# A change to a kernel

A Trainium2 kernel in raw Bass. Each change is traced through the code before it is run; then its result is given, and at the end why.

## The inputs

From the reference program:

~~~python
D_MODEL = 1024
BATCH = 1
SEQ = 128
DEPTH = 2
DEC_BATCH = 1
DEC_SEQ = 1024
PAST_LEN = 128
GRID_W = 64
EPS = 1e-6
N_BRANCH = 3
FN_WIDTH = D_MODEL // 4
FN_GROUPS = 4
POOL_WINDOWS = (2, 4, 8, 16)
POOL_WIDTH = D_MODEL // 4
POOL_GC = POOL_WIDTH // len(POOL_WINDOWS)
N_HEADS = 8
QK_NOPE = D_MODEL // 16
QK_ROPE = D_MODEL // 32
V_DIM = D_MODEL // 16
Q_RANK = D_MODEL // 4
KV_RANK = D_MODEL // 8
ATT_WIDTH = N_HEADS * V_DIM
ROPE_THETA = 10000.0
Q_BLOCK = 128
IN_SIZES = (FN_WIDTH, FN_WIDTH, POOL_WIDTH, POOL_WIDTH, Q_RANK, KV_RANK, QK_ROPE, ATT_WIDTH, N_BRANCH * D_MODEL)
IN_WIDTH = sum(IN_SIZES)
kernel_name = "hybrid_fourier_pool_mla_diffusion_step"
_drawn_inputs = setup_inputs
def setup_inputs(seed: int = 0) -> dict:
    key = jax.random.key(seed)
    ks = jax.random.split(key, 24)
    f32 = jnp.float32
    def nrm(k, shape, s):
        return jax.random.normal(k, shape, f32) * s
    return {
        'x_prompt': nrm(ks[0], (BATCH, SEQ, D_MODEL), 1.0),
        'x_sample': nrm(ks[1], (DEC_BATCH, DEC_SEQ, D_MODEL), 1.0),
        'cache_ckv': nrm(ks[2], (DEC_BATCH, DEPTH, PAST_LEN, KV_RANK), 1.0),
        'cache_krope': nrm(ks[3], (DEC_BATCH, DEPTH, PAST_LEN, QK_ROPE), 1.0),
        'c': nrm(ks[4], (DEC_BATCH, D_MODEL), 1.0),
        'c_ctx': nrm(ks[5], (D_MODEL,), 1.0),
        'norm_g': 1.0 + nrm(ks[6], (DEPTH, D_MODEL), 0.02),
        'w_mod': nrm(ks[7], (DEPTH, D_MODEL, 3 * D_MODEL), 0.5 * D_MODEL ** -0.5),
        'b_mod': nrm(ks[8], (DEPTH, 3 * D_MODEL), 0.01),
        'w_in': nrm(ks[9], (DEPTH, D_MODEL, IN_WIDTH), D_MODEL ** -0.5),
        'pool_w': nrm(ks[10], (DEPTH, len(POOL_WINDOWS), POOL_GC, POOL_GC), POOL_GC ** -0.5),
        'pool_scale': 1.0 + nrm(ks[11], (DEPTH, POOL_WIDTH), 0.02),
        'q_norm_g': 1.0 + nrm(ks[12], (DEPTH, Q_RANK), 0.02),
        'w_q_up': nrm(ks[13], (DEPTH, Q_RANK, N_HEADS * (QK_NOPE + QK_ROPE)), Q_RANK ** -0.5),
        'kv_norm_g': 1.0 + nrm(ks[14], (DEPTH, KV_RANK), 0.02),
        'w_kv_up': nrm(ks[15], (DEPTH, KV_RANK, N_HEADS * (QK_NOPE + V_DIM)), KV_RANK ** -0.5),
        'w_br_a': nrm(ks[16], (DEPTH, FN_WIDTH, D_MODEL), FN_WIDTH ** -0.5),
        'w_br_b': nrm(ks[17], (DEPTH, POOL_WIDTH, D_MODEL), POOL_WIDTH ** -0.5),
        'w_br_c': nrm(ks[18], (DEPTH, ATT_WIDTH, D_MODEL), ATT_WIDTH ** -0.5),
        'w_out': nrm(ks[19], (DEPTH, D_MODEL, D_MODEL), D_MODEL ** -0.5),
        'final_norm_g': 1.0 + nrm(ks[20], (D_MODEL,), 0.02),
    }
def setup_inputs(seed=0):
    import zlib
    import numpy as np
    out = dict(_drawn_inputs(seed))
    spreads = {}
    factors = {'cache_ckv': 8.0,
     'cache_krope': 8.0,
     'norm_g': 2.944,
     'b_mod': 3.979,
     'pool_scale': 8.0,
     'q_norm_g': 8.0,
     'w_q_up': 2.746,
     'kv_norm_g': 2.918,
     'final_norm_g': 2.947}
    for name, (base, spread) in spreads.items():
        noise = np.random.default_rng([zlib.crc32(name.encode()), seed]).standard_normal(out[name].shape)
        drawn = base * np.exp(spread * noise) if base else spread * noise
        out[name] = __import__('jax').numpy.asarray(drawn.astype(out[name].dtype))
    for name, factor in factors.items():
        out[name] = (out[name] * factor).astype(out[name].dtype)
    return out
~~~

## The kernel

This version passes the check below. Parts that the changes do not touch are left out, as marked.

~~~python
import numpy as np
from concourse import mybir
from concourse.alu_op_type import AluOpType as ALU
F32 = mybir.dt.float32
F32R = mybir.dt.float32r
ACT = mybir.ActivationFunctionType
AX = mybir.AxisListType
P = 128
D = 1024
DEPTH = 2
SEQ = 128
LAT = 1024
PAST = 128
TOK = LAT + SEQ
TT = TOK // P
KF = D // P
CH = 384
NCH = TOK // CH
CT = CH // P
HEADS = 8
NOPE, ROPE, VDIM = 64, 32, 64
QR, KVR = 256, 128
# ... lines 23 to 27 left out
COL_AIN, COL_AZ, COL_BIN, COL_BZ, COL_Q, COL_KV, COL_CZ, COL_G = 0, 256, 512, 768, 1024, 1280, 1440, 1952
# ... lines 29 to 34 left out
KVW = 224
def make_tables():
# ... lines 37 to 71 left out
    q_scale = np.zeros((P, TOK))
# ... lines 73 to 86 left out
def bank_plan():
    phases = []
    def add(layer, name, first, banks, count):
        phases.append(((layer, name), first, banks, count))
# ... lines 91 to 94 left out
    for l in range(DEPTH):
# ... lines 96 to 101 left out
        add(l, "pool", 0, 6, 6)
        add(l, "attn", 6, 2, len(attention_items()))
        add(l, "score", 0, 5, HEADS * (3 * TT - 2))
        add(l, "mixed", 5, 1, HEADS * GROUPS)
# ... lines 106 to 115 stand in the diff
    used = [0] * 8
    plan = {}
    for key, first, banks, count in phases:
        plan[key] = (first, banks, [used[first + i] for i in range(banks)])
# ... lines 120 to 132 stand in the diff
K_CHUNKS = ((0, 512), (512, 1024), (1024, 1280))
def parts(m):
    return 1 if m % TT == 8 else 3
def score_item(m, c):
    h, j = divmod(m, TT)
# ... lines 138 to 158 left out
VALUE_PARTS = ((0, 9), (9, 10))
# ... lines 160 to 186 left out
def hybrid_step(nc, x_prompt, x_sample, cache_ckv, cache_krope, c, c_ctx, norm_g, w_mod, b_mod, w_in,
# ... lines 188 to 191 left out
    class Region:
        def __init__(self, start, size):
            self.at, self.end = start, start + size
        def put(self, name, shape, dt=F32):
            t = nc.alloc_sbuf_tensor_at(name, [P] + shape, dt, offset=self.at)
            self.at += (4 * int(np.prod(shape)) + 31) // 32 * 32
            assert self.at <= self.end, name
            return t
    SZ_BR, SZ_RAW, SZ_XY, SZ_R2, SZ_WS, SZ_S = 36864, 16384, 73728, 36864, 16384, 17408
    at = base
    starts = {}
    for name, size in (("br", SZ_BR), ("ws", SZ_WS), ("raw", SZ_RAW), ("xy", SZ_XY), ("r2", SZ_R2), ("s", SZ_S)):
        starts[name] = (at, size)
        at += size
    def region(name):
# ... lines 207 to 213 stand in the diff
    r = Region(rope_at, 3072)
    rinvT = r.put("sum_inv_rows", [2, 2 * P])
    mixed_out = r.put("mixed_out", [2 * P])
    r = Region(rope_at, 3072)
    mod_sums = r.put("mod_sums", [2, 2, P])
# ... lines 219 to 225 stand in the diff
    silu_c = const.put("silu_c", [KF, 2])
    ssq = const.put("ssq", [CT])
    root = const.put("root", [CT])
    rinv = const.put("rinv", [CT])
    lat_ssq = const.put("lat_ssq", [2 * TT])
    lat_root = const.put("lat_root", [2 * TT])
    lat_rinv = const.put("lat_rinv", [2 * TT])
    negmax = const.put("negmax", [2])
    partmax = const.put("partmax", [2, 4])
# ... lines 235 to 246 stand in the diff
    r = region("xy")
    XH = r.put("xn_high", [KF, TOK], F32R)
    XL = r.put("xn_low", [KF, TOK], F32R)
    r = region("xy")
    qhatT = r.put("qhatT", [2, TOK])
    V = r.put("values", [KS, HEADS * VDIM])
# ... lines 253 to 260 left out
    H = region("r2").put("rows", [TT, D])
    Y = region("r2").put("merged", [KF, TOK])
# ... lines 263 to 269 left out
    r = region("r2")
    PT = r.put("probsT", [2, 2, 9, 2 * P], F32R)
    ws = region("ws").put("split_ws", [2, 2, KF, P], F32R)
    r = region("ws")
    dft_sd = r.put("dft_sd", [8, 256])
    U = r.put("dft_u", [8, 256])
    r = region("ws")
# ... lines 277 to 286 stand in the diff
    ckvT = r.put("ckvT", [KEYS])
# ... lines 288 to 298 stand in the diff
    PS = nc.alloc_psum_tensor("ps", [P, 8, 512], F32)
    sems = {}
    def S(name):
        if name not in sems:
            sems[name] = nc.alloc_semaphore(name)
        return sems[name]
    bank_full = [S(f"bank_full{b}") for b in range(8)]
    bank_free = [S(f"bank_free{b}") for b in range(8)]
# ... lines 307 to 312 left out
    def pe_takes(pe, l, phase, n):
        b, use = item(l, phase, n)
        if use:
            pe.wait_ge(bank_free[b], use)
        return b
    def filled(eng, l, phase, n):
        b, use = item(l, phase, n)
        eng.wait_ge(bank_full[b], use + 1)
        return b
    def read_out(eng, l, phase, n):
        b, use = item(l, phase, n)
        eng.wait_ge(bank_free[b], use + 1)
    units = []
    unit_at = {}
    def unit(key, srcs, split, release):
        unit_at[key] = len(units)
# ... lines 329 to 332 left out
    def split_unit(key, srcs, dest, release):
        nonlocal n_split
        unit(key, srcs, n_split, None)
        split_plan.append((unit_at[key], dest, last_in.get(dest)))
        last_in[dest] = release
        n_split += 1
    def wcols(w, l, c0, width=P):
        return w[l].rearrange("(k p) n -> p k n", p=P)[:, :, c0:c0 + width]
    for m in range(16):
        unit(("mod", 0, m), [(0, KF, wcols(w_mod, 0, m * P))], None, (0, "mod", m))
    for l in range(DEPTH):
        for u, (c0, width) in enumerate(TOK_UNITS):
            split_unit(("tok", l, u), [(0, KF, wcols(w_in, l, c0, width))], 2 + u if u < 2 else 4 + u,
                       (l, "tok", (TT if u < 2 else 2 * TT) - 1))
        last_in[0] = (l, "tok", 2 * TT - 1)
# ... lines 348 to 360 stand in the diff
    arrivals = [0] * 4
    arrived_at = []
    for n, (srcs, _, _) in enumerate(units):
# ... lines 364 to 372 left out
    split_k = {key: split_no[n] for key, n in unit_at.items() if n in split_no}
# ... lines 374 to 385 left out
    def load_units(sp, lo, hi):
        for n in range(lo, hi):
            srcs = units[n][0]
            if n >= 4:
                _, k, release = units[n - 4]
                if k is not None:
                    sp.wait_ge(S("split_low"), k + 1)
                elif len(release) == 1:
                    sp.wait_ge(S("mod_sum"), release[0])
                else:
# ... lines 396 to 404 stand in the diff
        eng.wait_ge(S("xn_low_even"), (n + 1) // 2)
        if n // 2:
            eng.wait_ge(S("xn_low_odd"), n // 2)
    Y_PIECES = [(ch, j) for ch in range(NCH) for j in range(KF - 1)] + [(ch, KF - 1) for ch in range(NCH)]
    def y_low_done(eng, l, ch):
        eng.wait_ge(S("y_low_even"), 4 * (l * NCH + ch + 1))
        eng.wait_ge(S("y_low_odd"), 4 * NCH * l + 3 * NCH + ch + 1)
# ... lines 412 to 416 left out
    def _(sp):
        sp.dma_start(ident[:], tab["ident"]).then_inc(S("ident_in"), 16)
        for row, src in ((0, b_mod[0].rearrange("(r p) -> r p", p=P)), (24, b_mod[1].rearrange("(r p) -> r p", p=P)),
# ... lines 420 to 423 left out
            sp.dma_start(vec_rows[row:row + src.shape[0], :], src).then_inc(S("vec_in"), 16)
# ... lines 425 to 432 left out
        for dst, src in ((q_scale, "q_scale"), (edge, "edge"), (pool_mat, "vec_zero")):
            sp.dma_start(dst[:], tab[src]).then_inc(S("const_in"), 16)
# ... lines 435 to 439 left out
        for l in range(DEPTH):
            for ch in range(NCH):
                low_done(sp, KF * ((l * NCH) + ch + 1))
                sl = slice(ch * CH, (ch + 1) * CH)
                sp.dma_start(park_hi[:, :, sl], XH[:, :, sl].bitcast(F32)).then_inc(S("parked"), 16)
                sp.dma_start(park_lo[:, :, sl], XL[:, :, sl].bitcast(F32)).then_inc(S("parked"), 16)
                if ch == 0:
                    load_units(sp, unit_at[("tok", l, 4)], unit_at[("tok", l, 5)] + 1)
            sp.dma_start(gq_rows[:], q_norm_g[l:l + 1, :].broadcast_to([P, QR])).then_inc(S("small_in"), 16)
            sp.dma_start(gkv_rows[:], kv_norm_g[l:l + 1, :].broadcast_to([P, KVR])).then_inc(S("small_in"), 16)
            sp.dma_start(wq_raw[:], w_q_up[l].rearrange("(k p) n -> p k n", p=P)).then_inc(S("small_in"), 16)
            sp.dma_start(wkv[:], w_kv_up[l]).then_inc(S("small_in"), 16)
            sp.dma_start(rope[:], tab["rope_rows"]).then_inc(S("small_in"), 16)
            sp.dma_start(kvk[:, 8, 0:KVR], cache_ckv[0, l]).then_inc(S("small_in"), 16)
# ... lines 454 to 462 stand in the diff
            load_units(sp, unit_at[("feat", l, 0)], unit_at[("feat", l, 9)] + 1)
            sp.wait_ge(S("lat_ready"), l + 1)
            sp.dma_start(new_ckv[0, l], kvk[:, 9, 0:KVR]).then_inc(S("stored"), 16)
            sp.dma_start(new_krope[0, l], kvk[:, 9, KVR:KVR + ROPE]).then_inc(S("stored"), 16)
            sp.wait_ge(S("parked"), 16 * 6 * (l + 1))
            filled(sp, l, "feat", 29)
            sp.dma_start(seq_dft[:], tab["seq_dft"]).then_inc(S("dft_in"), 16)
# ... lines 470 to 477 stand in the diff
            filled(sp, l, "score", (HEADS - 1) * (3 * TT - 2) - 1)
            sp.wait_ge(S("v_ready"), HEADS * (l + 1))
            back(XH, park_hi, 0, KF, "xn_back")
            back(XL, park_lo, 3, 4, "xn_back")
            filled(sp, l, "score", HEADS * (3 * TT - 2) - 1)
            back(XL, park_lo, 0, 3, "xn_back")
            back(XL, park_lo, 4, 6, "xn_back")
            filled(sp, l, "attn", attn[("t", TILES - 2, 2)])
# ... lines 486 to 496 stand in the diff
                if l == 0:
                    src = xs[:, t, :] if t < 8 else x_prompt[0]
                else:
                    src = rows_mid[:, t, :]
                sp.dma_start(H[:, t, :], src).then_inc(S(f"rows_in{t // CT}"), 16)
            if l + 1 == DEPTH:
                sp.dma_start(finalB[:], final_norm_g.rearrange("(a d) -> a d", a=1).broadcast_to([P, D])).then_inc(S("final_in"), 16)
# ... lines 504 to 517 left out
    def _(act):
        a = nc.scalar
        def split_high(key):
            k = split_k[key]
            n, dest, free_after = split_plan[k]
            arrived(act, n)
            if free_after:
                filled(act, *free_after)
            a.activation(split_dest(dest)[:, 0], raw_unit(n), ACT.Copy).then_inc(S("split_high"), 1)
# ... lines 527 to 535 left out
        def norm_roots(l, ch):
# ... lines 537 to 539 left out
            act.wait_ge(S("mean_sq"), l * NCH + ch + 1)
# ... lines 541 to 563 left out
        for l in range(DEPTH):
# ... lines 565 to 654 left out
            def lift(hh, gr):
# ... lines 656 to 658 left out
                if l * HEADS * GROUPS + G:
                    act.wait_ge(S("gated"), l * HEADS * GROUPS + G)
                rows = slice(VDIM * (hh % 2), VDIM * (hh % 2) + VDIM)
                lows = slice(VDIM * (1 - hh % 2), VDIM * (1 - hh % 2) + VDIM)
                a.activation(mixed_out[rows, 0:w], PS[lows, b, 0:w], ACT.Copy).then_inc(S("lifted"), 1)
            def beside_high(kind, h, i):
                if kind == "q":
# ... lines 666 to 669 left out
                    a.activation(qT[:, h % 2, 0, sl], qtmp[:, i % 2, :], ACT.Copy).then_inc(S("q_high"), 1)
# ... lines 671 to 675 left out
            def values_high(pair, part):
                k0, k1 = VALUE_PARTS[part]
# ... lines 678 to 683 left out
                a.activation(vh[:, k0:k1, 0:4:3, :], pair_values(pair, k0, k1), ACT.Copy).then_inc(S("v_high"), 1)
# ... lines 685 to 689 left out
            for s in range(STEPS):
# ... lines 691 to 700 left out
                                beside_high(*it)
                for it in beside(s):
                    if it[0] == "k":
                        beside_high(*it)
# ... lines 705 to 734 stand in the diff
            for u in (2, 3):
                split_high(("out", l, u))
            for u in range(4, 8):
                split_high(("out", l, u))
            if l + 1 < DEPTH:
                split_high(("tok", l + 1, 0))
# ... lines 741 to 743 left out
            else:
                for ch in range(NCH):
                    act.wait_ge(S("roots"), DEPTH * NCH + ch)
                    squares(DEPTH, ch)
                    act.wait_ge(S("mean_sq"), DEPTH * NCH + ch + 1)
                    a.activation(root[:], ssq[:], ACT.Sqrt).then_inc(S("roots"), 1)
    @block.gpsimd
    def _(pool):
        g = nc.gpsimd
        def split_low(key):
            k = split_k[key]
            n, dest, _ = split_plan[k]
            pool.wait_ge(S("split_high"), k + 1)
            d = split_dest(dest)
            g.tensor_tensor(d[:, 1], raw_unit(n), d[:, 0].bitcast(F32), ALU.subtract).then_inc(S("split_low"), 1)
        def norm_low(l, ch, f0=0, f1=KF):
            for f in range(f0 + f0 % 2, f1, 2):
# ... lines 761 to 763 left out
                g.tensor_tensor(XL[:, f, sl], vtmp[:, (ch * KF + f) % 3, :], XH[:, f, sl].bitcast(F32),
                                ALU.subtract).then_inc(S("xn_low_even"), 1)
# ... lines 766 to 769 left out
        for l in range(DEPTH):
# ... lines 771 to 804 left out
            def values_low(pair, part):
                own_done()
                done["v_ready"] += 1
                pool.wait_ge(S("v_high"), l * HEADS + 2 * pair + part + 1)
                k0, k1 = VALUE_PARTS[part]
                g.tensor_tensor(vh[:, k0:k1, 1:3, :], pair_values(pair, k0, k1), vh[:, k0:k1, 0:4:3, :].bitcast(F32),
                                ALU.subtract).then_inc(S("v_ready"), 1)
            def q_low(h, i):
                own_done()
                done["q_low"] += 1
                pool.wait_ge(S("q_high"), (l * HEADS + h) * 3 + i + 1)
                sl = slice(i * CH, (i + 1) * CH)
                g.tensor_tensor(qT[:, h % 2, 1, sl], qtmp[:, i % 2, :], qT[:, h % 2, 0, sl].bitcast(F32), ALU.subtract)\
                    .then_inc(S("q_low"), 1)
            def gated(hh, gr):
# ... lines 820 to 826 left out
                pool.wait_ge(S("pt_high"), l * HEADS * (3 * TT - 2) + score_item(m, gg) + 1)
                sums = rinvT[rows, gr % 2, :] if gr < 4 else rinvTp[rows, :]
                g.tensor_tensor(x, sums, x, ALU.mult).then_inc(S("scaled"), 1)
                pool.wait_ge(S("scaled"), l * HEADS * GROUPS + G + 1)
                read_out(pool, l, "mixed", G)
                g.tensor_tensor(x, mixed_out[rows, 0:w], x, ALU.mult).then_inc(S("gated"), 1)
# ... lines 833 to 837 left out
            for s in range(STEPS):
# ... lines 839 to 842 left out
                if group:
                    gated(*group)
                for kind, hh, i in beside(s):
# ... lines 846 to 878 stand in the diff
                for t in range(TT):
                    n = p * TT + t
                    if l + 1 < DEPTH and p == 3 and t in (1, 2):
                        split_low(("tok", l + 1, t - 1))
                    if t == 5 and p in (0, 1):
                        split_low(("out", l, 4 + 2 * p))
# ... lines 885 to 888 left out
                    dst = H[:, t, p * 256:(p + 1) * 256]
                    g.tensor_tensor(dst, dst, tmpw[:, n % 2, :], ALU.add).then_inc(S("rows_added"), 1)
# ... lines 891 to 893 left out
    def _(dve):
        v = nc.vector
        def norm_scale(l, ch, final=False):
            gch = l * NCH + ch
            dve.wait_ge(S("squares"), CT * (gch + 1))
            v.tensor_scalar(ssq[:], ssq[:], 1.0 / D, EPS, ALU.mult, ALU.add).then_inc(S("mean_sq"), 1)
# ... lines 900 to 904 left out
            for tt in range(CT):
                t = ch * CT + tt
                if final:
                    v.scalar_tensor_tensor(H[:, t, :], H[:, t, :], rinv[:, tt:tt + 1], finalB[:], ALU.mult,
                                           ALU.mult).then_inc(S("y_rows"), 1)
# ... lines 910 to 912 left out
        def norm_dve(l, ch, f0=0, f1=KF):
            for f in range(f0, f1):
# ... lines 915 to 919 left out
                v.tensor_copy(XH[:, f, sl], vtmp[:, n % 3, :]).then_inc(S("xn_high"), 1)
                if f % 2:
                    dve.wait_ge(S("xn_high"), l * NCH * KF + n + 1)
                    v.tensor_tensor(XL[:, f, sl], vtmp[:, n % 3, :], XH[:, f, sl].bitcast(F32), ALU.subtract)\
                        .then_inc(S("xn_low_odd"), 1)
        def later_modulation(n):
            l, m = LATER[n]
            b = filled(dve, 0, *later_item(n))
            if n:
                dve.wait_ge(S("mod_ready"), n)
            v.tensor_reduce(mod_pair[:], PS[:, b, 0:2 * P].rearrange("p (c m) -> p c m", c=2), AX.X, ALU.add)\
                .then_inc(bank_free[b], 1)
            read_out(dve, 0, *later_item(n))
            v.tensor_tensor(modT[:, l % 2, m, :], mod_pair[:], vecT[:, 24 * l + m:24 * l + m + 1].broadcast_to([P, 2]),
                            ALU.add).then_inc(S("mod_ready"), 1)
        def mod_products(n):
            nu = unit_at[("later", n)]
            arrived(dve, nu)
            for k in range(KF):
                for cond in range(2):
                    acc = mod_sums[:, n % 2, cond, :]
                    w = raw[:, nu % 4, k, :]
                    if k == 0:
                        v.tensor_scalar(acc, w, silu_c[:, k, cond:cond + 1], None, ALU.mult).then_inc(S("mod_sum"), 1)
                    else:
                        dve.wait_ge(S("mod_sum"), 16 * n + 2 * k + cond - 1)
                        v.scalar_tensor_tensor(acc, w, silu_c[:, k, cond:cond + 1], acc, ALU.mult, ALU.add)\
                            .then_inc(S("mod_sum"), 1)
# ... lines 948 to 953 left out
        v.tensor_copy(vecT[:], PS[:, 6, 0:84]).then_inc(bank_free[6], 1)
        read_out(dve, 0, "vec", 0)
        for m in range(16):
# ... lines 957 to 959 left out
            v.tensor_copy(mod_flat[0:2, m, :], PS[0:2, b, 0:P]).then_inc(bank_free[b], 1)
        b = filled(dve, 0, "modt", 0)
        v.tensor_tensor(modT[:, 0, 0:16, :], PS[:, b, 0:32].rearrange("p (m c) -> p m c", c=2),
                        vecT[:, 0:16].unsqueeze(2).broadcast_to([P, 16, 2]), ALU.add).then_inc(bank_free[b], 1)
        read_out(dve, 0, "modt", 0)
        scales(0)
        norm_dve(0, 0)
        for l in range(DEPTH):
            for ch in (1, 2):
# ... lines 969 to 976 stand in the diff
                squares = rot_tmp[:].rearrange("p a b -> p (a b)")
                v.tensor_tensor_reduce(squares, qlat[:, t, :], qlat[:, t, :], 1.0, 0.0, ALU.mult, ALU.add,
                                       lat_ssq[:, t:t + 1]).then_inc(S("lat_ssq"), 1)
                dve.wait_ge(S("lat_ssq"), 18 * l + 2 * t + 1)
                v.tensor_tensor_reduce(squares[:, 0:KVR], kvk[:, s, 0:KVR], kvk[:, s, 0:KVR], 1.0, 0.0, ALU.mult,
# ... lines 982 to 994 left out
            v.tensor_tensor(kr1, kr, rope[:, 0], ALU.mult).then_inc(S("rope_rot"), 1)
# ... lines 996 to 1013 left out
            for n in range(4):
                b = filled(dve, l, "turn", 6 + n)
                w = min(CH, KEYS - CH * n)
                v.tensor_copy(ckvT[:, CH * n:CH * n + w], PS[:, b, 0:w]).then_inc(bank_free[b], 1)
# ... lines 1018 to 1020 left out
            v.tensor_tensor(dd, atok[:, 0:4, :], atok[:, 4:8, :], ALU.subtract).then_inc(S("dft8"), 1)
# ... lines 1022 to 1025 left out
            v.tensor_tensor(atok[:, 2], dd[:, 1], dd[:, 3], ALU.subtract).then_inc(S("dft8"), 1)
# ... lines 1027 to 1045 left out
            def head_weights(h):
# ... lines 1047 to 1051 left out
                for a2 in range(2):
                    for hf in range(2):
                        dst = wq[:, u, :, 96 + 16 * a2 + 8 * hf:104 + 16 * a2 + 8 * hf]
# ... lines 1055 to 1123 left out
            def turned_low(m, gg):
                b = filled(dve, l, "attn", attn[("t", m, gg)])
                dve.wait_ge(S("pt_high"), l * HEADS * (3 * TT - 2) + score_item(m, gg) + 1)
                n = parts(m)
                v.tensor_tensor(turned_place(m, gg, 1), PS[:, b, 0:n * P].rearrange("p (k c) -> p k c", k=n),
                                turned_place(m, gg, 0).bitcast(F32), ALU.subtract).then_inc(bank_free[b], 1)
# ... lines 1130 to 1138 left out
            def unmix(hh, gr):
# ... lines 1140 to 1145 left out
                v.tensor_tensor(mixed_out[rows, 0:w], PS[rows, b, 0:w], mixed_out[rows, 0:w], ALU.add)\
                    .then_inc(bank_free[b], 1)
            maxes(0, 0)
            maxes(0, 1)
            for s in range(STEPS):
# ... lines 1151 to 1165 left out
                h, j = divmod(s, TT)
                if j == 7 and h + 2 < HEADS:
                    head_weights(h + 2)
            unmix(*mixed_in(STEPS - 1))
            def y_low_odd(ch, j):
                sl = slice(ch * CH, (ch + 1) * CH)
# ... lines 1172 to 1211 stand in the diff
                for t in range(TT):
                    n = p * TT + t
                    b = filled(dve, l, "out", n)
                    if n >= 2:
                        dve.wait_ge(S("rows_added"), 4 * TT * l + n - 1)
                    v.tensor_tensor(tmpw[:, n % 2, :], PS[:, b, 0:256], gateB[:, int(t == 8), p * 256:(p + 1) * 256],
                                    ALU.mult).then_inc(bank_free[b], 1)
# ... lines 1219 to 1225 left out
                if l == 0 and p == 0:
                    for n in later(3 * KF - 1):
                        later_modulation(n)
                    dve.wait_ge(S("mod_ready"), len(LATER))
# ... lines 1230 to 1233 left out
    def _(pe):
        mm = nc.tensor.matmul
        def three_pass(out, wh, wl, xh, xl, first, last):
            mm(out, wh, xh, start=first, stop=False)
            mm(out, wh, xl, start=False, stop=False)
            return mm(out, wl, xh, start=False, stop=last)
        def mod_item(m):
# ... lines 1241 to 1245 left out
            ins.then_inc(bank_full[b], 1)
        def mod_rows(n):
            b = pe_takes(pe, 0, *later_item(n))
            pe.wait_ge(S("mod_sum"), 16 * (n + 1))
            for cond in range(2):
                ins = nc.tensor.transpose(PS[:, b, cond * P:(cond + 1) * P], mod_sums[:, n % 2, cond, :], ident[:])
            ins.then_inc(bank_full[b], 1)
        def norm_turn(l, ch, f0, f1):
            if f0 == 0:
                pe.wait_ge(S("xhat"), 9 * l + CT * (ch + 1))
            for f in range(f0, f1):
# ... lines 1257 to 1259 left out
                ins.then_inc(bank_full[b], 1)
# ... lines 1261 to 1272 left out
        for l in range(DEPTH):
# ... lines 1274 to 1287 left out
            def columns(phase, l, u, ch, n):
                b = pe_takes(pe, l, phase, n)
                sl = slice(ch * CH, (ch + 1) * CH)
                weights = split_dest(split_plan[split_k[(phase, l, u)]][1])
                for k in range(KF):
                    ins = three_pass(PS[:, b, 0:CH], weights[:, 0, k, :], weights[:, 1, k, :], XH[:, k, sl],
                                     XL[:, k, sl], k == 0, k == KF - 1)
                ins.then_inc(bank_full[b], 1)
# ... lines 1296 to 1306 left out
            for kind in range(2):
                for n in range(4):
                    b = pe_takes(pe, l, "turn", 6 + 4 * kind + n)
                    for s in range(3 * n, min(3 * n + 3, KS)):
                        src = kvk[:, s, 0:P] if kind == 0 else kvk[:, s, KVW - P:KVW]
# ... lines 1312 to 1387 left out
            def mix(hh, gr, kts):
# ... lines 1389 to 1395 left out
                for kt in kts:
# ... lines 1397 to 1403 left out
                    last = kt == 8 or gr == 4
# ... lines 1405 to 1407 left out
                if last:
                    ins.then_inc(bank_full[b], 1)
# ... lines 1410 to 1412 left out
            for n in range(6):
# ... lines 1414 to 1419 left out
                ins.then_inc(bank_full[b], 1)
# ... lines 1421 to 1435 left out
            def gate_rows(n):
                cond, hf = n // 2, n % 2
                if n == 0:
                    pe.wait_ge(S("mod_ready"), 8 if l == 0 else len(LATER))
                b = pe_takes(pe, l, "gbc", n)
                for q in range(4):
                    f = 16 + 4 * hf + q
# ... lines 1443 to 1477 stand in the diff
                    b = pe_takes(pe, l, "out", p * TT + t)
                    sl = slice(t * P, (t + 1) * P)
                    for k in range(KF):
                        ins = three_pass(PS[:, b, 0:256], XH[:, k, sl], XL[:, k, sl], w[:, :, 0, k, :], w[:, :, 1, k, :],
                                         k == 0, k == KF - 1)
                    ins.then_inc(bank_full[b], 1)
# ... lines 1484 to 1493 left out
def kernel(**inputs):
# ... lines 1495 to 1499 left out
    arrays, args, tab = {}, [], {}
    for name in _INS:
        a = _np.ascontiguousarray(inputs[name])
        arrays[f"in_{name}"] = a
        args.append(nc.dram_tensor(f"in_{name}", a.shape, _mybir.dt.from_np(a.dtype), kind="ExternalInput").ap())
    for name, a in make_tables().items():
        a = _np.ascontiguousarray(a, dtype=_np.float32)
        arrays[f"tab_{name}"] = a
        tab[name] = nc.dram_tensor(f"tab_{name}", a.shape, _mybir.dt.float32, kind="ExternalInput").ap()
# ... lines 1509 to 1514 left out
~~~

## The check

Each version is built for the chip and then run in the instruction-level simulator with its race detector on. The run must end, and the outputs must be finite and agree with the reference within bounds. A version can fail by a data race, a semaphore race, a deadlock, NaN or inf, wrong values, a read of memory that it has not written, or a refusal by the build. The simulator fills memory that was never written with NaN and refuses most reads of bytes that still belong to an earlier tile.

## Change 1, to the kernel above

~~~diff
--- before.py
+++ after.py
@@ -106,10 +106,10 @@
         add(l, "gate", 0, 3, 3 * 3 * KF)
         add(l, "branch", 3, 3, 3 * 3 * KF)
         if l == 0:
-            add(l, "later", 6, 2, later(3 * KF - 2)[0])
+            add(l, "later", 6, 2, later(GATE_ROWS - 1)[0])
         add(l, "gbc", 6, 2, 4)
         if l == 0:
-            add(l, "last", 6, 2, len(LATER) - later(3 * KF - 2)[0])
+            add(l, "last", 6, 2, len(LATER) - later(GATE_ROWS - 1)[0])
         add(l, "out", 0, 6, 4 * TT)
         if l + 1 < DEPTH:
             add(l + 1, "norm", 6, 2, NCH * KF)
@@ -120,13 +120,15 @@
         for i in range(banks):
             used[first + i] += len(range(i, count, banks))
     return plan
+GATE_ROWS = 17
+BRANCH_TILES = ((0, 2), (2, 4), (4, 8))
 LATER = [(0, m) for m in range(16, 24)] + [(l, m) for l in range(1, DEPTH) for m in range(24)]
 NORM_IN_OUT = {5: (0, 0, 3), 6: (0, 3, 6), 7: (0, 6, 8)}
 NORM_IN_ROWS = {1: 1, 4: 2}
 def later(u):
     return range(len(LATER) * u // (3 * KF), len(LATER) * (u + 1) // (3 * KF))
 def later_item(n):
-    n0 = later(3 * KF - 2)[0]
+    n0 = later(GATE_ROWS - 1)[0]
     return ("later", n) if n < n0 else ("last", n - n0)
 TILES = HEADS * TT
 GROUPS = 5
@@ -207,7 +209,18 @@
         return Region(*starts[name])
     const = Region(at, 229344 - at)
     ident = const.put("ident", [P])
+    kept_at = const.at
     q_scale = const.put("q_scale", [TOK])
+    qtmp_at = const.at
+    qtmp = const.put("q_value", [2, CH])
+    r = Region(qtmp_at, 1536)
+    gq_rows = r.put("gq_rows", [QR])
+    gkv_rows = r.put("gkv_rows", [KVR])
+    pool_mat = const.put("pool_mat", [2, P])
+    r = Region(kept_at, 4 * 2 * TOK)
+    XB = r.put("branch_high_ab", [2, TOK], F32R)
+    const.at = r.end
+    gateB = Region(kept_at, 4 * 2 * TOK).put("gate_rows", [2, D])
     rope_at = const.at
     rope = const.put("rope", [2, 8, ROPE])
     rot_tmp = const.put("rot_tmp", [8, ROPE])
@@ -219,7 +232,6 @@
     mod_pair = r.put("mod_pair", [2])
     rinvTp = const.put("sum_inv_prompt", [P])
     edge = const.put("edge", [2, 4, PAD])
-    pool_mat = const.put("pool_mat", [2, P])
     modT = const.put("modT", [2, 24, 2])
     scaleT = const.put("scaleT", [KF, 2])
     vecT = const.put("vecT", [84])
@@ -235,12 +247,9 @@
     partsum = const.put("partsum", [2, 4])
     rowsum = const.put("rowsum", [2])
     sum_inv = const.put("sum_inv", [2])
-    qtmp_at = const.at
-    qtmp = const.put("q_value", [2, CH])
-    r = Region(qtmp_at, 1536)
-    gq_rows = r.put("gq_rows", [QR])
-    gkv_rows = r.put("gkv_rows", [KVR])
     BR = region("br").put("branch", [KF, TOK])
+    BS = region("br").put("branch_split", [KF, TOK], F32R)
+    tmpw = Region(starts["br"][0] + 32768, 4096).put("tmpw", [2, 256])
     bs = region("br").put("split_br", [4, 2, KF, P], F32R)
     wlat = Region(starts["br"][0] + 4 * 2 * 2 * KF * P, SZ_BR + SZ_WS).put("split_latent", [2, KF, LATENT], F32R)
     raw = region("raw").put("raw", [4, KF, P])
@@ -277,10 +286,6 @@
     P1 = r.put("probs1", [TOK])
     vh = r.put("head_values", [KS, 4, VDIM], F32R)
     PTp = r.put("probsT_prompt", [2, P], F32R)
-    r = region("ws")
-    gateB = r.put("gate_rows", [2, D])
-    finalB = r.put("final_rows", [D])
-    tmpw = r.put("tmpw", [2, 256])
     r = region("s")
     wq_raw = r.put("wq_raw", [2, HEADS * (NOPE + ROPE)])
     wkv = r.put("wkv", [HEADS * P])
@@ -288,11 +293,16 @@
     wq = r.put("wq_head", [2, 2, P])
     r = region("s")
     xhat = r.put("xhat", [CT, D])
+    final_at = r.at
     vtmp = r.put("xn_value", [3, CH])
+    finalB = Region(final_at, 4 * D).put("final_rows", [D])
     r = region("s")
     sig = r.put("sigmoids", [3, CH])
     prod = r.put("products", [2, CH])
-    wbr = r.put("branch_weights", [2, KF, P])
+    wbr_at = r.at
+    wbr = r.put("branch_weights", [2, 4, P])
+    wbr_high = r.put("branch_weights_high", [2, 4, P], F32R)
+    wbr_low = Region(wbr_at, 4 * 2 * 4 * P).put("branch_weights_low", [2, 4, P], F32R)
     r = region("ws")
     vec_rows = r.put("vec_rows", [P])
     mod_flat = r.put("mod_flat", [16, P])
@@ -348,13 +358,13 @@
         for u, c0 in enumerate(FEAT_COLS):
             split_unit(("feat", l, u), [(0, KF, wcols(w_in, l, c0))], 2 + u if u < 2 else u % 2, (l, "feat", 3 * u + 2))
         for u in range(3 * KF):
-            split_unit(("gate", l, u), [(0, KF, wcols(w_in, l, COL_G + (u % 3) * D + (u // 3) * P))],
+            split_unit(("gate", l, u), [(0, KF, wcols(w_in, l, COL_G + (u // KF) * D + (u % KF) * P))],
                        u % 2, (l, "gate", 3 * u + 2))
             for n in (later(u) if l == 0 else ()):
                 lm, m = LATER[n]
                 unit(("later", n), [(0, KF, wcols(w_mod, lm, m * P))], None, (16 * (n + 1),))
         for u in range(8):
-            split_unit(("out", l, u), [(0, KF, wcols(w_out, l, u * P))], 2 + u % 4,
+            split_unit(("out", l, u), [(0, KF, wcols(w_out, l, u * P))], (0, 1, 2, 3, 4, 5, 0, 1)[u],
                        (l, "out", (u // 2) * TT + TT - 1))
         for d in range(6, 10):
             last_in[d] = (l, "out", 4 * TT - 1)
@@ -396,9 +406,13 @@
                     filled(sp, *release)
             for k0, k1, src in srcs:
                 sp.dma_start(raw_unit(n)[:, k0:k1, :], src).then_inc(raw_in[n % 4], 16)
-    def load_branch(sp, l, j):
-        for k0, k1, src in ((0, 2, w_br_a), (2, 4, w_br_b), (4, 8, w_br_c)):
-            sp.dma_start(wbr[:, j % 2, k0:k1, :], wcols(src, l, j * P)).then_inc(S(f"branch_in{j % 2}"), 16)
+    def load_branch(sp, l, u):
+        b3, j = divmod(u, KF)
+        k0, k1 = BRANCH_TILES[b3]
+        sp.dma_start(wbr[:, u % 2, 0:k1 - k0, :], wcols((w_br_a, w_br_b, w_br_c)[b3], l, j * P))\
+            .then_inc(S(f"branch_in{u % 2}"), 16)
+    def branch_high(k):
+        return XB[:, k % 2, :] if k < 4 else BS[:, k - 4, :]
     def rows_arrived(eng, ch, times):
         eng.wait_ge(S(f"rows_in{ch}"), 16 * CT * times)
     def low_done(eng, n):
@@ -454,9 +468,9 @@
             for off in (128, 160, 192):
                 sp.dma_start(kvk[:, 8, off:off + ROPE], cache_krope[0, l]).then_inc(S("small_in"), 16)
             if l:
-                filled(sp, l - 1, "pool", 5)
-            else:
-                sp.wait_ge(S("const_in"), 48)
+                for dst, src in ((q_scale, "q_scale"), (pool_mat, "vec_zero")):
+                    sp.dma_start(dst[:], tab[src]).then_inc(S("const_in"), 16)
+            sp.wait_ge(S("const_in"), 48 + 32 * l)
             for g in range(4):
                 o = 64 * (g % 2)
                 sp.dma_start(pool_mat[o:o + 64, g // 2, o:o + 64], pool_w[l, g]).then_inc(S("small_in"), 16)
@@ -470,8 +484,8 @@
             sp.dma_start(chan_dft[:], tab["chan_dft"]).then_inc(S("dft_in"), 16)
             load_units(sp, unit_at[("gate", l, 0)], unit_at[("gate", l, 0)] + 4)
             filled(sp, l, "attn", attn[("k", HEADS - 1, 2)])
-            for j in range(2):
-                load_branch(sp, l, j)
+            for u in range(2):
+                load_branch(sp, l, u)
             def back(full, parked, k0, k1, name, ch=None):
                 sl = slice(0, TOK) if ch is None else slice(ch * CH, (ch + 1) * CH)
                 sp.dma_start(full[:, k0:k1, sl].bitcast(F32), parked[:, k0:k1, sl]).then_inc(S(name), 16)
@@ -486,11 +500,11 @@
             for ch in range(NCH):
                 back(XL, park_lo, 6, KF, f"xn_back{ch}", ch)
             at_unit = unit_at[("gate", l, 0)] + 4
-            for j in range(2, KF):
-                load_units(sp, at_unit, unit_at[("gate", l, 3 * j)])
-                at_unit = unit_at[("gate", l, 3 * j)]
-                filled(sp, l, "branch", 9 * (j - 1) - 1)
-                load_branch(sp, l, j)
+            for u in range(2, 3 * KF):
+                load_units(sp, at_unit, unit_at[("gate", l, u)] + 1)
+                at_unit = unit_at[("gate", l, u)] + 1
+                filled(sp, l, "branch", 3 * (u - 2) + 2)
+                load_branch(sp, l, u)
             load_units(sp, at_unit, unit_at[("out", l, 3)] + 1)
             y_low_done(sp, l, NCH - 1)
             for t in range(TT):
@@ -705,30 +719,55 @@
                 if new_values(s):
                     values_high(*new_values(s))
             lift(*mixed_in(STEPS - 1))
+            def branch_tile_high(k):
+                a.activation(branch_high(k), BR[:, k, :], ACT.Copy).then_inc(S("br_high"), 1)
+            def branch_weights_high(u):
+                k0, k1 = BRANCH_TILES[u // KF]
+                act.wait_ge(S(f"branch_in{u % 2}"), 16 * (l * 3 * KF // 2 + u // 2 + 1))
+                a.activation(wbr_high[:, u % 2, 0:k1 - k0, :], wbr[:, u % 2, 0:k1 - k0, :], ACT.Copy)\
+                    .then_inc(S("wbr_high"), 1)
             split_high(("gate", l, 0))
+            act.wait_ge(S("q_low"), HEADS * 3 * (l + 1))
+            branch_tile_high(0)
             split_high(("gate", l, 1))
+            branch_tile_high(1)
+            branch_weights_high(0)
             def y_high(ch, j):
                 sl = slice(ch * CH, (ch + 1) * CH)
                 if ch == 0 and j == 0:
-                    act.wait_ge(S("y_sum"), 48 * l + 42)
+                    act.wait_ge(S("y_sum"), 48 * l + 45)
                 if j == KF - 1:
                     act.wait_ge(S("y_sum"), 48 * l + 45 + ch + 1)
                 a.activation(XH[:, j, sl], Y[:, j, sl], ACT.Copy).then_inc(S("y_high"), 1)
             for n in range(24):
+                if n == KF:
+                    filled(act, l, "branch", 3 * KF - 1)
+                    branch_tile_high(2)
+                    branch_tile_high(3)
+                    act.wait_ge(S("gated"), HEADS * GROUPS * (l + 1))
+                    branch_tile_high(4)
+                if n == KF + 1:
+                    branch_tile_high(5)
+                if n == 2 * KF:
+                    filled(act, l, "branch", 6 * KF - 1)
+                    branch_tile_high(6)
+                    branch_tile_high(7)
+                if n == 23:
+                    split_high(("out", l, 0))
                 for ch in range(NCH):
                     b = filled(act, l, "gate", 3 * n + ch)
                     if 3 * n + ch >= 3:
                         read_out(act, l, "branch", 3 * n + ch - 3)
                     a.activation(sig[:, ch, :], PS[:, b, 0:CH], ACT.Sigmoid).then_inc(bank_free[b], 1)
                     if n == 23:
-                        if ch == 0:
-                            filled(act, l, "branch", 68)
-                            split_high(("out", l, 0))
+                        if ch == NCH - 1:
                             split_high(("out", l, 1))
                         for j in range(KF - 1):
                             y_high(ch, j)
                 if n + 2 < 24:
                     split_high(("gate", l, n + 2))
+                if n + 1 < 24:
+                    branch_weights_high(n + 1)
             for ch in range(NCH):
                 y_high(ch, KF - 1)
             filled(act, l, "branch", 71)
@@ -846,33 +885,45 @@
                     if kind == "q":
                         q_low(hh, i)
             own_done()
+            def branch_weights_low(u):
+                k0, k1 = BRANCH_TILES[u // KF]
+                pool.wait_ge(S("wbr_high"), l * 3 * KF + u + 1)
+                g.tensor_tensor(wbr_low[:, u % 2, 0:k1 - k0, :], wbr[:, u % 2, 0:k1 - k0, :],
+                                wbr_high[:, u % 2, 0:k1 - k0, :].bitcast(F32), ALU.subtract).then_inc(S("wbr_low"), 1)
+            def merged(u, ch):
+                q = 3 * (u - KF) + ch
+                sl = slice(ch * CH, (ch + 1) * CH)
+                read_out(pool, l, "branch", 3 * u + ch)
+                if u < 2 * KF:
+                    read_out(pool, l, "branch", 3 * (u - KF) + ch)
+                else:
+                    pool.wait_ge(S("y_sum"), 48 * l + q - 23)
+                g.tensor_tensor(Y[:, u % KF, sl], Y[:, u % KF, sl], prod[:, q % 2, :], ALU.add).then_inc(S("y_sum"), 1)
+            def y_low_even(ch):
+                for jj in range(0, KF, 2):
+                    sl = slice(ch * CH, (ch + 1) * CH)
+                    pool.wait_ge(S("y_high"), l * NCH * KF + Y_PIECES.index((ch, jj)) + 1)
+                    g.tensor_tensor(XL[:, jj, sl], Y[:, jj, sl], XH[:, jj, sl].bitcast(F32), ALU.subtract)\
+                        .then_inc(S("y_low_even"), 1)
             split_low(("gate", l, 0))
             split_low(("gate", l, 1))
-            for j in range(KF):
-                for b in range(3):
-                    if 3 * j + b == 23:
-                        split_low(("out", l, 0))
-                        split_low(("out", l, 1))
-                        for ch in range(NCH):
-                            for jj in range(0, KF, 2):
-                                sl = slice(ch * CH, (ch + 1) * CH)
-                                pool.wait_ge(S("y_high"), l * NCH * KF + Y_PIECES.index((ch, jj)) + 1)
-                                g.tensor_tensor(XL[:, jj, sl], Y[:, jj, sl], XH[:, jj, sl].bitcast(F32), ALU.subtract)\
-                                    .then_inc(S("y_low_even"), 1)
-                    if b:
-                        for ch in range(NCH):
-                            q = 6 * j + (b - 1) * 3 + ch
-                            sl = slice(ch * CH, (ch + 1) * CH)
-                            read_out(pool, l, "branch", (3 * j + b) * 3 + ch)
-                            if b == 1:
-                                read_out(pool, l, "branch", 3 * j * 3 + ch)
-                            else:
-                                pool.wait_ge(S("y_sum"), 48 * l + q - 2)
-                            g.tensor_tensor(Y[:, j, sl], Y[:, j, sl], prod[:, q % 2, :], ALU.add)\
-                                .then_inc(S("y_sum"), 1)
-                    n = 3 * j + b
-                    if n + 2 < 24:
-                        split_low(("gate", l, n + 2))
+            branch_weights_low(0)
+            for u in range(24):
+                if u < 23:
+                    for ch in (range(NCH) if u >= KF else ()):
+                        merged(u, ch)
+                if u + 2 < 24:
+                    split_low(("gate", l, u + 2))
+                if u + 1 < 24:
+                    branch_weights_low(u + 1)
+            split_low(("out", l, 0))
+            y_low_even(0)
+            y_low_even(1)
+            split_low(("out", l, 1))
+            merged(23, 0)
+            merged(23, 1)
+            y_low_even(2)
+            merged(23, 2)
             for u in (2, 3):
                 split_low(("out", l, u))
             for p in range(4):
@@ -969,8 +1020,7 @@
                 norm_scale(l, ch)
                 norm_dve(l, ch)
             dve.wait_ge(S("small_in"), SMALL * (l + 1))
-            if l == 0:
-                dve.wait_ge(S("const_in"), 48)
+            dve.wait_ge(S("const_in"), 48 + 32 * l)
             for t in range(TT):
                 s = t if t < 8 else 9
                 read_out(dve, l, "tok", TT + t)
@@ -1172,40 +1222,44 @@
                 dve.wait_ge(S("y_high"), l * NCH * KF + Y_PIECES.index((ch, j)) + 1)
                 v.tensor_tensor(XL[:, j, sl], Y[:, j, sl], XH[:, j, sl].bitcast(F32), ALU.subtract)\
                     .then_inc(S("y_low_odd"), 1)
-            for j in range(KF):
-                for b3 in range(3):
-                    u = 3 * j + b3
+            def branch_tile_low(k):
+                dve.wait_ge(S("br_high"), KF * l + k + 1)
+                v.tensor_tensor(BS[:, k, :], BR[:, k, :], branch_high(k).bitcast(F32), ALU.subtract)\
+                    .then_inc(S("br_low"), 1)
+            def gated_product(u, ch):
+                n = u * 3 + ch
+                read_out(dve, l, "gate", n)
+                b = filled(dve, l, "branch", n)
+                if u < KF:
+                    dst = Y[:, u, ch * CH:(ch + 1) * CH]
+                else:
+                    q = n - 3 * KF
+                    if q >= 2:
+                        dve.wait_ge(S("y_sum"), 48 * l + q - 1)
+                    dst = prod[:, q % 2, :]
+                v.tensor_tensor(dst, PS[:, b, 0:CH], sig[:, ch, :], ALU.mult).then_inc(bank_free[b], 1)
+            for u in range(3 * KF):
+                for k in {0: (0, 1), KF: (2, 3, 4), KF + 1: (5,), 2 * KF: (6, 7)}.get(u, ()):
+                    branch_tile_low(k)
+                if u == GATE_ROWS:
+                    for n in range(4):
+                        b = filled(dve, l, "gbc", n)
+                        v.tensor_copy(gateB[:, n // 2, (n % 2) * 512:(n % 2) * 512 + 512], PS[:, b, :])\
+                            .then_inc(bank_free[b], 1)
+                for ch in range(NCH):
                     if u == 3 * KF - 1:
-                        for n in range(4):
-                            if n == 0:
-                                filled(dve, l, "gate", 3 * u - 1)
-                            b = filled(dve, l, "gbc", n)
-                            v.tensor_copy(gateB[:, n // 2, (n % 2) * 512:(n % 2) * 512 + 512], PS[:, b, :])\
-                                .then_inc(bank_free[b], 1)
-                            if n < NCH:
-                                for jj in (1, 3, 5):
-                                    y_low_odd(n, jj)
+                        for cc in ((0, 1) if ch == 0 else (2,) if ch == 2 else ()):
+                            for jj in (1, 3, 5):
+                                y_low_odd(cc, jj)
+                    gated_product(u, ch)
+                if u == 3 * KF - 1:
                     for ch in range(NCH):
-                        n = u * 3 + ch
-                        read_out(dve, l, "gate", n)
-                        b = filled(dve, l, "branch", n)
-                        sl = slice(ch * CH, (ch + 1) * CH)
-                        if b3 == 0:
-                            dst = Y[:, j, sl]
-                        else:
-                            q = 6 * j + (b3 - 1) * 3 + ch
-                            if q >= 2:
-                                dve.wait_ge(S("y_sum"), 48 * l + q - 1)
-                            dst = prod[:, q % 2, :]
-                        v.tensor_tensor(dst, PS[:, b, 0:CH], sig[:, ch, :], ALU.mult).then_inc(bank_free[b], 1)
-                    if u == 3 * KF - 1:
-                        for ch in range(NCH):
-                            y_low_odd(ch, KF - 1)
-                    if l == 0:
-                        for n in (later(u - 1) if u else ()):
-                            later_modulation(n)
-                        for n in later(u):
-                            mod_products(n)
+                        y_low_odd(ch, KF - 1)
+                if l == 0:
+                    for n in (later(u - 1) if u else ()):
+                        later_modulation(n)
+                    for n in later(u):
+                        mod_products(n)
             for n in range(4):
                 read_out(dve, l, "gbc", n)
             for p in range(4):
@@ -1443,35 +1497,34 @@
                     ins = nc.tensor.transpose(PS[:, b, q * P:(q + 1) * P],
                                               modT[:, l % 2, f, cond:cond + 1].broadcast_to([P, P]), ident[:])
                 ins.then_inc(bank_full[b], 1)
-            for j in range(KF):
-                for b3 in range(3):
-                    u = 3 * j + b3
-                    pe.wait_ge(S("split_low"), split_k[("gate", l, u)] + 1)
-                    for ch in range(NCH):
-                        if u == 0:
-                            if ch == 0:
-                                pe.wait_ge(S("xn_back"), 64 * (l + 1))
-                            pe.wait_ge(S(f"xn_back{ch}"), 16 * (l + 1))
-                        columns("gate", l, u, ch, 3 * u + ch)
-                        if u == 3 * KF - 1:
-                            gate_rows(ch)
-                    if u == 3 * KF - 1:
-                        gate_rows(3)
-                    for n in (later(u - 1) if l == 0 and u else ()):
-                        mod_rows(n)
-                    pe.wait_ge(S(f"branch_in{j % 2}"), 48 * (l * KF // 2 + j // 2 + 1))
-                    k0, k1 = ((0, 2), (2, 4), (4, 8))[b3]
-                    if j == 0 and b3 == 2:
-                        pe.wait_ge(S("gated"), HEADS * GROUPS * (l + 1))
-                    for ch in range(NCH):
-                        b = pe_takes(pe, l, "branch", 3 * u + ch)
-                        for k in range(k0, k1):
-                            ins = mm(PS[:, b, 0:CH], wbr[:, j % 2, k, :], BR[:, k, ch * CH:(ch + 1) * CH],
-                                     start=(k == k0), stop=(k == k1 - 1))
-                        ins.then_inc(bank_full[b], 1)
+            for u in range(3 * KF):
+                pe.wait_ge(S("split_low"), split_k[("gate", l, u)] + 1)
+                for ch in range(NCH):
+                    if u == 0:
+                        if ch == 0:
+                            pe.wait_ge(S("xn_back"), 64 * (l + 1))
+                        pe.wait_ge(S(f"xn_back{ch}"), 16 * (l + 1))
+                    columns("gate", l, u, ch, 3 * u + ch)
+                    if u == GATE_ROWS:
+                        gate_rows(ch)
+                if u == GATE_ROWS:
+                    gate_rows(3)
+                for n in (later(u - 1) if l == 0 and u else ()):
+                    mod_rows(n)
+                k0, k1 = BRANCH_TILES[u // KF]
+                if u % KF == 0:
+                    pe.wait_ge(S("br_low"), KF * l + k1)
+                pe.wait_ge(S("wbr_low"), l * 3 * KF + u + 1)
+                for ch in range(NCH):
+                    b = pe_takes(pe, l, "branch", 3 * u + ch)
+                    sl = slice(ch * CH, (ch + 1) * CH)
+                    for k in range(k0, k1):
+                        ins = three_pass(PS[:, b, 0:CH], wbr_high[:, u % 2, k - k0, :], wbr_low[:, u % 2, k - k0, :],
+                                         branch_high(k)[:, sl], BS[:, k, sl], k == k0, k == k1 - 1)
+                    ins.then_inc(bank_full[b], 1)
             for p in range(4):
                 pe.wait_ge(S("split_low"), split_k[("out", l, 2 * p + 1)] + 1)
-                w = bs[:, 2 * (p % 2):2 * (p % 2) + 2]
+                w = (ws[:, 0:2], bs[:, 0:2], bs[:, 2:4], ws[:, 0:2])[p]
                 for t in range(TT):
                     if p == 0 and t % CT == 0:
                         y_low_done(pe, l, t // CT)
~~~

### Trace

1. Diff by hunk:
- `bank_plan`, `GATE_ROWS = 17`, `later_item`: item split between "later" and "last" on banks 6 and 7.
- `const`: `q_scale`, `qtmp` and `pool_mat` side by side, with `XB` and `gateB` over them.
- `tmpw` in br, `BS` over `BR`, `finalB` in s, `wbr` halved, `wbr_high` and `wbr_low` new.
- Units: gate columns by `u // KF`, out destinations `(0,1,2,3,4,5,0,1)`.
- `load_branch` per unit; second-layer reload of `q_scale` and `pool_mat`, `const_in` 48 + 32l.
- SP gate and branch load loop rewritten around `at_unit`.
- ACT, Pool, DVE, PE: split branch operands (`br_high`, `br_low`, `wbr_high`, `wbr_low`), `y_sum` counts, three-pass branch matmuls, gate rows at unit 17.

2. Space. `q_scale` 4608 + `qtmp` 3072 + `pool_mat` 1024 = 8704 bytes, under `XB` at 9216, so `const` grows by 512. `base` and `PAD` are in left-out lines, so the total cannot be formed. Region s: 4608 + 3072 + 4096 + 4096 = 15872, within 17408. `tmpw` sits at 32768..34816 of 36864, past `bs`, which ends at 32768. These fit.

3. Do `XB` writes hit live data? ACT waits `q_low >= HEADS * 3 * (l + 1)` before `branch_tile_high(0)`, so the last `qtmp` use is over, and each `q_scale` use fed a `qtmp`. Tile 2 reuses `XB[:, 0]` after `filled(act, l, "branch", 3 * KF - 1)`, item 23, the last of unit 7. `BS[:, 0]` for tile 4 follows the same wait. Tile 6 into `BS[:, 2]` follows item 47. `gateB` is written at u = 17, after PE has passed unit 15, the last user of `XB`. Closed by PE's in-order completion, as the Trainium skill's TensorE page states.

4. Does `wbr_low` over `wbr` lose data? Pool's subtract writes each element at its own input's address, after `wbr_high >= 24l + u + 1`, so ACT has read the raw weights. The next load of slot u%2 waits `filled(sp, l, "branch", 3 * (u - 2) + 2)`, the last reader of unit u−2. `branch_in`: one DMA per unit, 12 per parity per layer; ACT waits 16 * (12l + u//2 + 1). For l=0, u=0: 16; l=1, u=23: 384. The counts agree.

5. Out weights. Units 0,1 go to destinations 0,1 (`ws`), 2,3 to `bs[0:2]`, 4,5 to `bs[2:4]`, 6,7 to `ws`. PE's tuple for p reads the same places. Out 0 follows gate item 68 and out 1 follows gate item 71, as `last_in` records them.

6. `y_sum`: q = 3(u − 8) + ch runs 0..47. DVE waits q − 1 before reusing a `prod` slot, Pool waits q − 23 for the earlier add to the same `Y` slice (q − 24). ACT's y_high(0,0) waits 45, meaning all q through unit 22; column tiles 0 to 6 are complete then. j = 7 waits 45 + ch + 1. Closed.

7. SP load loop, layer 0. `later(u)` gives 1, 1, 2 units in turn: `later(0)` = {0}, `later(1)` = {1}, `later(2)` = {2, 3}. With G the index of gate 0, the units run G gate 0, G+1 later 0, G+2 gate 1, G+3 later 1, G+4 gate 2, G+5 and G+6 later, G+7 gate 3. `load_units(G, G+4)` loads four. `at_unit` = G+4. u=2 loads G+4..G+4; u=3 loads G+5..G+7. Every unit is loaded once. Last trip u=23 ends at gate 23. Sound.

8. SP load loop, layer 1. The unit list has `for n in (later(u) if l == 0 else ())`, so gates stand one after another: gate u at G+u. The early call again loads `unit_at[("gate", l, 0)]` to + 4: gates 0, 1, 2, 3. `at_unit` = G+4. Is the cursor still right after the first trip? At u=2, `load_units(sp, at_unit, unit_at[("gate", l, u)] + 1)` is range(G+4, G+3), empty. Then `at_unit = unit_at[("gate", l, u)] + 1` moves the cursor back to G+3. At u=3 the call is range(G+3, G+4): gate 3 is loaded a second time. The old loop began at `3 * j` = 6, above 4, so it never stepped back.

9. Does any wait cover that second load? In `load_units`, n = G+3 waits only for the release of unit n−4, a feature unit split before the first load of gate 3. That wait is already met. The preceding `filled(sp, l, "branch", 2)` shows that PE has finished branch unit 0. PE reached it through gate 0's split, `br_low` and `wbr_low`; none of these needs gate 3. The only observer of gate 3's first load is ACT in `split_high(("gate", l, 3))`, issued at n=1 after gate unit 1's three sigmoids. Nothing sends ACT's read, or Pool's, on to SP before the second load. So the second DMA writes the same raw slot unordered against ACT's read and Pool's read in `split_low`. The Trainium skill's DMA page says that two DMAs are not ordered by their queue; a wait on the completion semaphore orders them. Equal bytes do not remove the conflict.

10. Semaphore side. The second load adds a further 16 to `raw_in` for this slot. `arrivals` is computed once per unit, so gate 7, the next user, can be taken as arrived after the duplicate's increment, before its own DMA lands. That gives a further unordered read of the slot. It comes after the first overlap of step 9, because ACT splits gate 3 before gate 7.

11. Remaining places. `const_in` in layer 1: two DMAs, 48 + 32 = 80, awaited by SP before the `pool_w` writes and by DVE. ACT's wait at n=8 for branch 23 needs from ACT only work already issued, such as the splits and sigmoids through unit 7, so no cycle appears there.

12. Weighing: the duplicate load of gate 3 in layer 1 is issued on every schedule with no ordering wait. A data race on the raw slot is forecast first; a semaphore race on `raw_in` is the nearest alternative. Layer 0 is expected to run clean.

Verdict before the run: it fails with a data race (chance of passing: 4 in 100).

### Result

The version failed with a data race.

~~~text
RaceCondition: Single-core race (core 0)
READ(raw_85) without proper synchronization with prior op WRITE(raw_85) that updates raw_in3 to 480, but this READ only waited on raw_in3 >= 464. The prior op is SDMA packets on HWDGE queue of SP (qSPDynamicHW) engines 0,1,2,3,4,5,6,7,8,9,10,11,12,13,14,15 (#242 on engine 0).
Prior Instruction I-547 :  SP DMACopy wait:S[split_low]>=64 out=[dt.float32@raw_85_set+3072:[[4096, 128], [128, 8], [1, 128]]] in=[dt.float32@in_w_in_set+5146912:[[5024, 128], [643072, 8], [1, 128]]] queue=qSPDynamicHW mode=Copy oob_is_err=True cce_op=AluOpType.bypass single_packet=False ant_dge_precooked=True  update:S[raw_in3]+=16
Current Instruction I-4525 : ACT Activation wait:S[bank_full2]>=145 out=[dt.float32r@split_ws_105_set+2048:[[4096, 128], [1, 1024]]] in=[dt.float32@raw_85_set+3072:[[4096, 128], [1, 1024]], 0, 1, 0] func=ActivationFunctionType.Copy  update:S[split_high]++1
~~~

## Trying a fix

Steps 8 and 9 found it. The prior write, lifting `raw_in3` to 480 after `split_low` 64, is gate 3's second load in layer 1; the ACT read waits only for the first load's 464. The repair must keep `at_unit` from stepping back from G+4.

~~~diff
--- before.py
+++ after.py
@@ -503,5 +503,5 @@
             for u in range(2, 3 * KF):
                 load_units(sp, at_unit, unit_at[("gate", l, u)] + 1)
-                at_unit = unit_at[("gate", l, u)] + 1
+                at_unit = max(at_unit, unit_at[("gate", l, u)] + 1)
                 filled(sp, l, "branch", 3 * (u - 2) + 2)
                 load_branch(sp, l, u)
~~~

In layer 1 the cursor stays at G+4 for u = 2 and 3, then u = 4 loads gate 4, so each unit is loaded once and `raw_in3` again matches `arrivals`. Layer 0 keeps its ranges. No storage or wait changes. The remaining risk is a later fault of layer 1 that the stop hid: `finalB` over `wbr_high` is ordered by `y_low_done`, and the moved out weights look ordered, though some lines are left out. Chance of passing: 87 in 100.

The patched version passed the check.

The run confirms that one load per gate unit ends the race and that the check finds nothing further in layer 1's remaining gate, output and final work; the patched version was not run on a chip. The patch cures the fault: the surplus transfer and its increment are gone. It adds no wait and gives up no overlap and no part of the change. The printed code shows no other place to mend.

## Why change 1 failed

Here the read's wait covers only the first load, and the second load waits for neither ACT's read nor Pool's. The DMA page of the Trainium skill adds that a place in the same queue does not order a DMA after an earlier DMA's writes; a wait on the earlier DMA's completion semaphore does. Before the change the first loop target was gate 6, beyond the four units loaded early, so the cursor could only advance. A chip can be harmed: the duplicate's bytes are equal, but its extra 16 lets gate 7's wait pass before its load lands, so stale weights can be read (not run).

The trace in hindsight. Steps 8 and 9 decided it. Step 2 rests on left-out lines for the total of `const`; the build accepting the kernel settles that. Step 10's early pass for gate 7 follows from `arrivals` being counted once per unit, though the lines that fill it are left out; the message does not name it, and the patched version lacks it because the duplicate is gone. The pass also supports the closures in steps 3 to 6 and 11 in the simulator.

To carry over. When a prefetch loop's stride changes while a fixed number of units is loaded ahead, run the cursor's first trips for every layout of the unit list and check that it never moves backwards.
